# A change to a kernel

A Trainium2 kernel in Tile. Each change is traced through the code before it is run; then its result is given, and at the end why.

## The inputs

From the reference program:

~~~python
D_MODEL = 1024
BATCH = 1
SEQ = 512
DEPTH = 2
N_META = 16
HEAD_DIM = 64
D_MIX = D_MODEL
GROUP_W = D_MIX // 4
N_HEADS = GROUP_W // HEAD_DIM
D_FF = 4 * D_MODEL
RET_CHUNK = 64
GLA_CHUNK = 16
ROPE_BASE = 10000.0
RWKV_DECAY_RANK = 64
RWKV_A_RANK = 64
RWKV_V_RANK = 32
RWKV_G_RANK = 160
S5_CH = 16
S5_GROUPS = GROUP_W // S5_CH
S5_STATE = 64
NORM_EPS = 1e-6
RWKV_LN_EPS = 64e-5
RET_COLS = 4 * GROUP_W
HGRN_COLS = 4 * GROUP_W
RWKV_SPLITS = (GROUP_W, GROUP_W, GROUP_W, RWKV_DECAY_RANK, RWKV_A_RANK, RWKV_G_RANK)
RWKV_COLS = sum(RWKV_SPLITS)
S5_COLS = GROUP_W
N_IN = RET_COLS + HGRN_COLS + RWKV_COLS + S5_COLS
kernel_name = 'hybrid_parallel_heads_ret_hgrn2_rwkv7_s5'
_first_inputs = setup_inputs
_narrow_inputs = setup_inputs
~~~

The reference program's inputs, by name, type and shape:

~~~text
x: float32 [1, 512, 1024]
meta_tokens: float32 [16, 1024]
norm_mix_g: float32 [2, 1024]
w_in: float32 [2, 1024, 3360]
hgrn_lb_logits: float32 [2, 256]
hgrn_norm_g: float32 [2, 64]
rwkv_mu: float32 [2, 1056]
rwkv_w0: float32 [2, 256]
rwkv_w_up: float32 [2, 64, 256]
rwkv_a0: float32 [2, 256]
rwkv_a_up: float32 [2, 64, 256]
rwkv_g_up: float32 [2, 160, 256]
rwkv_k_k: float32 [2, 256]
rwkv_k_a: float32 [2, 256]
rwkv_r_k: float32 [2, 4, 64]
rwkv_ln_w: float32 [2, 256]
rwkv_ln_b: float32 [2, 256]
rwkv_v0: float32 [1, 256]
rwkv_v_down: float32 [1, 256, 32]
rwkv_v_up: float32 [1, 32, 256]
s5_a_re: float32 [2, 16, 64]
s5_a_im: float32 [2, 16, 64]
s5_log_dt: float32 [2, 16]
s5_b_re: float32 [2, 16, 64, 16]
s5_b_im: float32 [2, 16, 64, 16]
s5_c_re: float32 [2, 16, 16, 64]
s5_c_im: float32 [2, 16, 16, 64]
s5_d: float32 [2, 256]
s5_glu_w: float32 [2, 256, 256]
s5_glu_b: float32 [2, 256]
w_out: float32 [2, 1024, 1024]
norm_ffn_g: float32 [2, 1024]
w_ffn_up: float32 [2, 1024, 4096]
w_ffn_down: float32 [2, 4096, 1024]
norm_f_g: float32 [1024]
~~~

## The kernel

This version passes the check below. Parts that the changes do not touch are left out, as marked.

~~~python
import math, contextlib, numpy as np
import concourse.bass as bass
import concourse.tile as tile
from concourse import mybir
F32=mybir.dt.float32; F32R=mybir.dt.float32r; U8=mybir.dt.uint8; I32=mybir.dt.int32
AF=mybir.ActivationFunctionType; ALU=mybir.AluOpType
T=528; NM=16; PADT=48; TP=576
def consts():
    c={}
    c['ident']=np.eye(128,dtype=np.float32)
    c['onesb']=np.kron(np.eye(2),np.ones((64,64))).astype(np.float32)
    s=np.arange(64)
    rho=(s[:,None]<=s[None,:]); al=(s[:,None]<s[None,:])
    c['gmask']=np.tile(np.concatenate([rho,al],1),(2,1)).astype(np.float32)
    m1=(s[:,None]//32==s[None,:]//32)&(s[:,None]%32<16)&(s[None,:]%32>=16)
    c['m1']=np.tile(m1,(2,1)).astype(np.float32)
    rows=np.arange(12)
    c['dmask']=np.repeat((rows[:,None]//4==np.arange(3)[None,:]),64,1).astype(np.float32)
    f=np.arange(128); w=np.arange(64)
    c['hmask']=np.stack([(f[:,None]//(2*m)==w[None,:]//m)&((f[:,None]//m)%2==0) for m in (1,2,4,8,16,32)],1).astype(np.float32)
    c['causal']=(f[:,None]<=f[None,:]).astype(np.float32)
    half=32
# ... lines 23 to 29 left out
    c['cs']=np.stack([cs,sn],1).astype(f32)
    g=np.ones((128,3,8)); e=np.ones((128,3,8))
    for si,(t0,C,L) in enumerate(LSEGS):
        for u in range(2*C):
            for h in range(2):
                p=-(t0+L*(u%C)+np.arange(L)+1.0)*lg[2*(u//C)+h]
                g[:L,si,2*u+h]=np.exp(p); e[:L,si,2*u+h]=64e-6*np.exp(2*p)
    c['gtab']=g.astype(f32); c['etab']=e.astype(f32)
    c['ind']=np.stack([((rows[:,None]%4)//2==a)&(rows[:,None]%2==f[None,:]//64) for a in range(2)],1).astype(np.float32)
    return c
SEGS=((0,3),(3,6),(6,9))
C05=float(np.float32(math.exp(-0.5)))
class Env:
    pass
import heapq, collections
STEP=1; WARM=6500.0; LEAST=3200.0; SWITCH=.092; KEEP=1.5; WCOLS=256; WCOST=.112; WSAFE=.4; FLB=2; NPRE=3; TURNS=10; NPS=[3,3,1,1]
class _Engine:
    def __init__(s,eng,name,sched): s.eng=eng; s.name=name; s.sched=sched
    def __getattr__(s,op):
        f=getattr(s.eng,op)
        def g(*a,**k): s.sched.record(s.name,op,f,a,k)
        return g
class _Op:
    __slots__=("e","op","f","a","k","deps","pre","cost","succ","ready","cols","nbytes","chain","label","pri","order","mode","at")
TICK=10.24/3
def _box(x):
    sh=x.tensor.shape; st=[1]*len(sh)
    for i in range(len(sh)-2,-1,-1): st[i]=st[i+1]*sh[i+1]
    o=x.offset; dims=[(s,n) for s,n in x.ap if n>1 and s]
    hi=o+sum(s*(n-1) for s,n in dims)
    lo=[]; r=o
    for s in st: lo.append(r//s); r%=s
    up=list(lo)
    for s,n in dims:
        d=next((i for i in range(len(st)) if s%st[i]==0 and sh[i]>1),None)
        if d is None or up[d]+s//st[d]*(n-1)>=sh[d]: return (o,hi,None)
        up[d]+=s//st[d]*(n-1)
    return (o,hi,tuple(zip(lo,up)))
def _meet(a,b):
    if a[0]>b[1] or b[0]>a[1]: return False
    if a[2] is None or b[2] is None: return True
    return all(p<=w and v<=q for (p,q),(v,w) in zip(a[2],b[2]))
def _within(a,b):
    if a==b: return True
    if a[2] is None or b[2] is None: return False
    return all(v<=p and q<=w for (p,q),(v,w) in zip(a[2],b[2]))
class Sched:
    def __init__(s,tc):
        s.tc=tc; nc=s.nc=tc.nc
        s.clk={n:.57 for n in ("tensor","vector","scalar","gpsimd","sync")}; s.queue=(.57,0.0); s.recent=[]; s.tiling=(None,None); s.bank={}; s.tag={}; s.idle=None
        s.prev={}; s.tags={}; s.psum=set(); s.done={}; s.label=''; s.pri=None; s.after=set()
        s.start()
        for n in s.clk: setattr(s,n,_Engine(getattr(nc,n),n,s))
    def __getattr__(s,n): return getattr(s.nc,n)
    def start(s): s.ops=[]; s.wr={}; s.rd={}; s.users={}; s.first={}
    def tile(s,pool,pn,shape,dt,name,tag,bufs,psum=False):
        x=pool.tile(shape,dt,name=name,tag=tag,bufs=bufs)
        n=x.tensor.name
        if psum: s.psum.add(n); s.bank[n]=x; s.tag[n]=tag
        s.tags.setdefault((pn,tag),(bufs,[]))[1].append(n)
        return x
    def record(s,e,op,f,a,k):
        o=_Op(); o.e=e; o.op=op; o.mode=o.at=None; o.f=f; o.a=a; o.k=k; o.succ=[]; o.cols=o.nbytes=0; o.ready=0.0; o.chain=None; o.label=s.label; o.pri=s.pri
        if s.pri is not None: s.pri+=1
        out=k["out"] if "out" in k else a[0]
        ins=[x for x in list(a)+list(k.values()) if hasattr(x,"tensor") and x is not out]
        n=1
        for d in out.shape[1:]: n*=d
        price(o,out,ins,n)
        i=len(s.ops); deps=set()
        if op=="matmul":
            t=(out.tensor.name,out.offset)
            if k.get("start"): s.first[t]=i
            else: o.chain=s.first.get(t)
        if op=="matmul" and not k.get("start") or op=="copy_predicated": ins.append(out)
        for x,w in [(y,0) for y in ins]+[(out,1)]:
            t=x.tensor.name
            b=(0,1<<40,((0,1<<40),)) if t in s.psum else _box(x)
            W=s.wr.setdefault(t,[]); R=s.rd.setdefault(t,[])
            for c,j in W:
                if j!=i and _meet(b,c): deps.add(j)
            if w:
                for c,j in R:
                    if j!=i and _meet(b,c): deps.add(j)
                s.wr[t]=[(c,j) for c,j in W if not _within(c,b)]+[(b,i)]
                s.rd[t]=[(c,j) for c,j in R if j==i or not _within(c,b)]
            else: R.append((b,i))
            u=s.users.setdefault(t,[])
            if not u or u[-1]!=i: u.append(i)
            o.ready=max(o.ready,s.done.get(t,0.0))
        o.deps=deps; o.order=s.after-deps; s.ops.append(o)
    def run(s,key,back=False):
        ops=s.ops; N=len(ops)
        clk={e:0.0 for e in s.clk} if back else dict(s.clk); hw,dma=(0.0,0.0) if back else s.queue; mode,place=s.tiling; recent=collections.deque(s.recent); act=sum(x for _,x in recent); idle=[0]*N
        ready={e:[] for e in clk}; late={e:[] for e in clk}
        left=[len(o.succ if back else o.pre) for o in ops]; at=[0.0 if back else o.ready for o in ops]; T=[0.0]*N; Z=[0.0]*N
        push=heapq.heappush; pop=heapq.heappop
        for i,o in enumerate(ops):
            if not left[i]: push(late[o.e],(at[i],i))
        for _ in ops:
            t=1e18
            for x in clk:
                p=late[x]; r=ready[x]
                while p and p[0][0]<=clk[x]:
                    i=pop(p)[1]; push(r,(key[i],i))
                u=clk[x] if r else p[0][0] if p else 1e18
                if u<t: t=u; e=x
            p=late[e]; r=ready[e]
            while p and p[0][0]<=t:
                i=pop(p)[1]; push(r,(key[i],i))
            if e!="tensor" or back: i=pop(r)[1]; o=ops[i]; c=o.cost
            else:
                x=r[0]
                if ops[x[1]].mode!=mode:
                    y=min((y for y in r if y[0]<x[0]+KEEP and ops[y[1]].mode==mode),default=None)
                    if y is not None: x=y
                if x is r[0]: pop(r)
                else: r.remove(x); heapq.heapify(r)
                i=x[1]; o=ops[i]; c=o.cost
                if s.idle is not None:
                    p=clk[e]; n=0
                    while n<32:
                        while recent and recent[0][0]<p-TICK: act-=recent.popleft()[1]
                        if p+WCOST<=t:
                            if act<WARM: recent.append((p,WCOLS)); act+=WCOLS; n+=1
                            p+=WCOST
                            continue
                        while recent and recent[0][0]<t-TICK: act-=recent.popleft()[1]
                        if act>=LEAST: break
                        recent.append((t,WCOLS)); act+=WCOLS; n+=1; t+=WCOST; p=t
                    idle[i]=n
                    if n: mode=(128,128)
                if o.mode!=mode: c+=SWITCH
                elif o.at is not None and o.at!=place: c=c/2+.006
                mode=o.mode; place=o.at
                recent.append((t,o.cols)); act+=o.cols
            T[i]=t
            if o.nbytes:
                clk[e]=t+.06
                if back: hw=max(hw,t)+max(o.cost,o.nbytes/360e3); z=hw+.65
                else: hw=max(hw,t)+o.cost; z=dma=max(dma,hw+(.784 if e=="scalar" else .65))+o.nbytes/360e3
            else:
                z=clk[e]=t+c
            Z[i]=z
            for j,l in (o.pre if back else o.succ):
                if z+l>at[j]: at[j]=z+l
                left[j]-=1
                if not left[j]: push(late[ops[j].e],(at[j],j))
        return T,Z,(clk,(hw,dma),(mode,place),list(recent),idle)
    def flush(s,turns=0):
        ops=s.ops
        last={}
        for (pn,tag),(bufs,names) in s.tags.items(): last.setdefault(pn,[]).extend(names[-bufs:])
        for (pn,tag),(bufs,names) in s.tags.items():
            for q,t in enumerate(names):
                if t not in s.users: continue
                if q>=bufs: before=[names[q-bufs]]
                else: before=last.get(pn-1,[]) if isinstance(pn,int) else []
                mine=set(s.users[t]); old=set(i for x in before for i in s.users.get(x,[])); at=max([s.done.get(x,0.0) for x in before],default=0.0)
                for i in s.users[t]:
                    if not ops[i].deps&mine: ops[i].deps|=old; ops[i].ready=max(ops[i].ready,at)
        for o in ops: o.pre=[(j,lat(ops[j],o)) for j in o.deps]+[(j,-1e9) for j in o.order]
        for i,o in enumerate(ops):
            for j,l in o.pre: ops[j].succ.append((i,l))
        chain=lambda x: [o.pri-1e9 if o.pri is not None else x[i if o.chain is None else o.chain] for i,o in enumerate(ops)]
        best=None; key=list(range(len(ops)))
        def attempt(key,n):
            nonlocal best
            for it in range(n):
                if it: key=chain([-z for z in s.run([-z for z in Z],True)[1]])
                T,Z,state=s.run(key); m=max(Z)
                if best is None or m<max(best[1]): best=T,Z,state
        attempt(key,1)
        if turns:
            best=None; attempt(chain([-z for z in s.run([-z for z in s.run(key)[1]],True)[1]]),turns)
        T,Z,(s.clk,s.queue,s.tiling,s.recent,idle)=best
        for t in s.users: s.done[t]=max(Z[i] for i in s.users[t])
        for k,i in s.keep_warm(T,idle):
            if k is None: o=ops[i]; e=o.e; x=o.f(*o.a,**o.k)
            else: e="tensor"; x=s.nc.tensor.matmul(s.bank[k][:,:WCOLS],s.idle[:,:128],s.idle[:,:WCOLS],start=True,stop=True)
            if e in s.prev: s.tc.add_manual_dep(x.ins,s.prev[e].ins.name,mybir.DependencyInfo(mybir.DependencyClass.NoSync,mybir.DependencyReason.DATA),reason="order")
            s.prev[e]=x
        s.start()
    def keep_warm(s,T,idle):
        ops=s.ops; order=sorted((t,i) for i,t in enumerate(T))
        first={}
        for t,i in order:
            o=ops[i]
            if o.e=="tensor":
                n=(o.k["out"] if "out" in o.k else o.a[0]).tensor.name
                if n not in first: first[n]=t
        free={}
        for (pn,tag),(bufs,names) in s.tags.items():
            if names[0] not in s.psum: continue
            for q,n in enumerate(names):
                if n in first:
                    old=names[q-bufs] if q>=bufs else None
                    free[n]=0.0 if old is None else s.done.get(old,0.0)
        by={}
        for n in free: by.setdefault(s.tag[n],[]).append((first[n],n))
        for x in by.values(): x.sort()
        out=[]; at=dict.fromkeys(by,0)
        for t,i in order:
            if idle[i]:
                for g,x in by.items():
                    while at[g]<len(x) and x[at[g]][0]<t: at[g]+=1
                f,n=min(((free[x[at[g]][1]],x[at[g]][1]) for g,x in by.items() if at[g]<len(x)),default=(1e9,None))
                p=t-WCOST*idle[i]
                for _ in range(idle[i]):
                    if f+WSAFE<=p: out.append((n,i))
                    p+=WCOST
            out.append((None,i))
        return out
AFTER={"vector":.07,"scalar":.05,"tensor":.165,"gpsimd":.0}
WAIT={"vector":.034,"scalar":.035,"tensor":.054,"gpsimd":.079,"sync":.02}
def lat(p,c):
    if p.nbytes: return .92
    if p.e=="tensor" and c.e=="tensor": return 0.0
    return AFTER[p.e]+(.104 if p.e==c.e=="vector" else .092 if p.e==c.e=="scalar" else WAIT[c.e])
def price(o,out,ins,n):
    e=o.e; op=o.op; d=lambda x: math.prod(x.shape[1:])
    if op=="dma_start":
        flat=all(all(p[0]==q[0]*q[1] for p,q in zip(x.ap[1:],x.ap[2:])) for x in (out,ins[0]))
        o.nbytes=4*n*out.shape[0]; o.cost=.457 if flat or out.shape[0]<64 and out.space!=ins[0].space else .63; return
    if e=="tensor":
        up=lambda x: 32 if x<=32 else 64 if x<=64 else 128
        start=lambda x: x.offset//math.prod(x.tensor.shape[1:])
        K=ins[0].shape[0]; M=out.shape[0]; o.mode=(up(K),up(M)); o.at=(start(ins[0]),start(out)) if min(o.mode)<128 else None
        w=.0045+M/1200.0
        if op=="transpose": o.cols=n*K/128.0; o.cost=w
        elif ins[0].dtype==F32R: o.cols=n*K/128.0; o.cost=max(w,n/2250.0+.004)
        else: o.cols=2*n*K/128.0; o.cost=max(2*w,n/600.0+.003)
        return
    ps=any(str(x.space).endswith(bass.MemoryType.PSUM) for x in ins)
    n=max([n]+[d(x) for x in ins])
    if e=="vector":
        if op=="tensor_tensor_scan": o.cost=.06+n*.00213
        elif op=="copy_predicated": o.cost=.06+n*.00143
        elif op=="reciprocal": o.cost=.11+n*.0063
        elif op in ("tensor_scalar","tensor_copy"): o.cost=.115+n*(.00104 if ps else .0006)
        else: o.cost=.135+n*.00103 if ps else .1+n*.00112
    elif e=="scalar": o.cost=.14+n*.00084+.06*(len(ins)>1)
    elif op=="memset": o.cost=.06+n*.00083
    elif o.k.get("op")==ALU.pow: o.cost=.19+.2035*n
    elif op=="tensor_copy": o.cost=.4+n*.00065
    else: o.cost=.37+n*(.00157 if o.k.get("op")==ALU.subtract else .00205)
def c4(x):
    return x.rearrange("p a (c t) -> p a c t",t=64)
def fl2(x):
    return x.rearrange("p u t -> p (u t)")
def fl(x):
    return x.rearrange("p a c t -> p a (c t)")
def head_rsqrt(E,tag,sq,k,nm,mx,t,u):
# ... lines 283 to 285 left out
    for c in range(k):
        for a in range(2):
            nc.tensor.matmul(p[:,c,a],sq[:,a,64*c:64*c+64],E.onesb[:,0::64],start=True,stop=True)
    nc.vector.tensor_scalar(out=t,in0=p.rearrange("p c a h -> p (c a h)"),scalar1=mx,scalar2=None,op0=ALU.max)
    nc.gpsimd.tensor_tensor(out=t,in0=t,in1=E.mhalf[0:64,0:4*k],op=ALU.pow)
    yield
# ... lines 292 to 296 left out
    for a in range(2):
        q=E.ps([128,64*k],f"hq{a}"+nm,tag)
        nc.tensor.matmul(q,E.ind[:4*k,a],u.rearrange("p c t -> p (c t)"),start=True,stop=True)
        r.append(q)
    return r
def tm_norm(E,po,P,eps,nm,center,tg,scale=1.0/64):
# ... lines 303 to 319 left out
def back(E,tag,xs,pt,n,nm):
    t=E.ps([128,n],f"bk{pt}{tag}{nm}",tag)
    for e,P,x in xs:
        E.nc.tensor.transpose(t[:,e:e+P],x[:P,128*pt:128*pt+128],E.ident[:P,:P])
    return t
LSEGS=((0,1,16),(16,2,128),(272,2,128))
def units(x,L):
    return x.rearrange("p a (c t) -> p (a c) t",t=L)
def tmajor(E,tag,src,L,nm):
    U=src.shape[1]
    p=E.ps([L,U,128],"tm"+nm,tag)
    for u in range(U): E.nc.tensor.transpose(p[:,u],src[:,u],E.ident)
    return p
def lin_attn(E,tag,sg,si,AT,Q,K,v,ds,tot,S,scale,eps,tk,tx,ty):
# ... lines 334 to 338 left out
    xf=x.rearrange("p u h d -> p (u h) d")
    if ds is not None:
        nc.gpsimd.tensor_tensor(out=xf,in0=v.rearrange("p u (h d) -> p (u h) d",h=2),in1=ds.unsqueeze(2).to_broadcast([L,2*U,64]),op=ALU.mult)
    yield
    p=E.ps([128,U,64],"kv"+sg,tag)
    for u in range(U):
        if si==2 and u%2: continue
        for hp in range(2):
            q=slice(64*hp,64*hp+64)
            mm(p[q,u],kt[:,u,q],v[:,u,q],start=True,stop=True)
    pv=p.rearrange("p (a c) d -> p a c d",a=2)
    for hp in range(2):
        q=slice(64*hp,64*hp+64)
        if si==0: nc.scalar.copy(S[q,0,:,hp],pv[q,:,0])
        else:
            for c in range(2 if si==1 else 1):
                if tot is None: TT(out=S[q,i0+c+1,:,hp],in0=S[q,i0+c,:,hp],in1=pv[q,:,c],op=ALU.add)
                else:
                    for a in range(2):
# ... lines 358 to 363 left out
    pf=po.rearrange("p u h d -> p (u h) d")
    if ds is None: nc.scalar.copy(xf,pf)
    else: TT(out=xf,in0=pf,in1=xf,op=ALU.add)
    vv=E.sb([128,2*U],"nv"+sg,"nv"+sg[0],1)[:L]
# ... lines 368 to 376 left out
def gated(E,tag,sg,si,x,g,out):
    nc=E.nc
    t0,C,L=LSEGS[si]; U=2*C
    g_,gz=g
    nc.scalar.activation(g_,gz,AF.Tanh,scale=0.5)
    nc.vector.scalar_tensor_tensor(out=g_,in0=g_,scalar=1.0,in1=gz,op0=ALU.add,op1=ALU.mult)
    p=E.ps([128,2,C*L],"bk"+sg,tag)
    for u in range(U): nc.tensor.transpose(p[:,u//C,L*(u%C):L*(u%C)+L],x[:,u].rearrange("p h d -> p (h d)"),E.ident[:L,:L])
    for a in range(2): out(a,t0,C*L,p[:,a],g_[:,a])
    yield
def states(E,tag,sg,S,k):
    if S is None:
        S=E.sb([128,k+1,2,64],f"S{sg}",tag)
        E.nc.gpsimd.memset(S[:,0],0.0)
    else: E.nc.scalar.copy(S[:,0],S[:,k])
    return S
def hgrn(E,load,par,out,layer,tag="hg"):
    nc=E.nc
    TT=nc.vector.tensor_tensor; STT=nc.vector.scalar_tensor_tensor; TS=nc.vector.tensor_scalar; ACT=nc.scalar.activation
    mm=nc.tensor.matmul
    S=E.sb([128,4,2,2,64],f"Sh{layer}","Sh"); nc.gpsimd.memset(S,0.0)
    A={}; Bd={}
# ... lines 399 to 401 left out
    for si,(t0,C,L) in enumerate(LSEGS):
# ... lines 403 to 406 left out
        Q=load("q",si,"h0"); f_=load("f",si,"h1"); v=load("i",si,"h2")
# ... lines 408 to 414 left out
        F=f_
# ... lines 416 to 418 left out
        QK=st("QK","h4")
        nc.gpsimd.tensor_tensor(out=QK,in0=Q,in1=K,op=ALU.mult)
        TT(out=Q,in0=Q,in1=F,op=ALU.mult)
        AT=A[L]; B=Bd[L]
# ... lines 423 to 425 left out
        def bd(m):
            for hp in range(2):
                q=slice(64*hp,64*hp+64)
                nc.scalar.copy(B[q,:,hp].rearrange("p u (b t) -> p u b t",t=m),Qu.rearrange("p u (b z t) -> p u b z t",z=2,t=m)[q,:,:,1])
# ... lines 430 to 432 left out
        while m<L:
            half=m==64; R=64 if half else L; nb=L//(2*m)
            if li: bd(m); yield
            P=E.ps([R,2*U,L//2],f"lv{m}{sg}",tag)
# ... lines 437 to 442 left out
            N=2*n//(2*m)
# ... lines 444 to 457 left out
        def fin(si=si,sg=sg,x=x,n=n):
            yield
            g=(E.sb([128,2,n],"g"+sg,"h1"),load("g",si,"h3"))
            yield from gated(E,tag,sg,si,x,g,lambda a,t0,w,o,g: out(a,t0,w,o,par['ng'],g))
        if si==0: first=fin()
        else:
            if si==1: yield from first
            yield from fin()
def ret(E,load,cs,out,layer,tag="mx"):
    nc=E.nc
    TT=nc.vector.tensor_tensor; STT=nc.vector.scalar_tensor_tensor; ACT=nc.scalar.activation
    mm=nc.tensor.matmul
    S=E.sb([128,4,2,2,64],f"Sr{layer}","s6"); nc.gpsimd.memset(S,0.0)
    for si,(t0,C,L) in enumerate(LSEGS):
# ... lines 472 to 478 left out
        for nm,ta,tb_ in (("q","s1","s2"),("k","s3","s10")):
            qk.append((load(nm,si,ta),load(nm+"s",si,tb_)))
        yield
        vt=E.sb([128,U,128],"tv"+sg,"s8")[:L]
# ... lines 483 to 487 left out
        Q,K=units(qk[0][0],L),units(qk[1][0],L)
        AT=E.sb([L,U,2,L],"AT"+sg,"s5")
        yield
        for u in range(U):
            P=[E.ps([L,L],f"rs{hp}{u}{sg}",tag) for hp in range(2)]
# ... lines 493 to 500 left out
def rwkv(E,load,par,wts,out,layer,vfirst,tag="rw"):
    nc=E.nc
    TT=nc.vector.tensor_tensor; STT=nc.vector.scalar_tensor_tensor; TS=nc.vector.tensor_scalar; ACT=nc.scalar.activation
    mm=nc.tensor.matmul; V=nc.vector
    c3=lambda x:x.rearrange("p a (c t) -> p (a c) t",t=64)
    def dims(i):
        c0,c1=SEGS[i]
        k=c1-c0; sg=f"L{layer}c{c0}"
        def st(shape,nm,tg=None,bufs=1): return E.sb(shape,f"{nm}_{sg}",tg or "R"+nm,bufs)
        return c0,k,64*k,64*c0,sg,4*k,2*k,st
    at=dict(early=0,rest=0,main=0,fin=0); X_={}; Y_={}
    def early():
        for sn in range(len(SEGS)):
# ... lines 514 to 537 left out
            W=st([128,2*k,65],"W")
# ... lines 539 to 549 left out
    def main():
        Zs=None
        for sn in range(len(SEGS)):
# ... lines 553 to 559 left out
            wl=st([128,2*k,1],"wl"); nc.gpsimd.tensor_copy(wl,W[:,:,64:65])
            for hp,q in enumerate(ha):
                STT(out=rv[q,:,1+hp,:],in0=c3(kk)[q],scalar=-1.0,in1=W[q,:,0:64],op0=ALU.mult,op1=ALU.mult)
                TT(out=bv[q,:,hp,:],in0=c3(aa)[q],in1=Wi[q],op=ALU.mult)
            TT(out=rav[:,:,:,0,:],in0=c4(r),in1=W[:,:,1:65].rearrange("p (a c) t -> p a c t",a=2),op=ALU.mult)
            TT(out=kx,in0=kx,in1=g_,op=ALU.mult)
            for hp,q in enumerate(ha): TT(out=bv[q,:,1-hp,:],in0=c3(kx)[q],in1=Wi[q],op=ALU.mult)
            yield
            Gm=st([128,k,4,128],"Gm")
            Gh=Gm.rearrange("p c (a h) t -> p c a h t",h=2)
            Gf=Gm.rearrange("p c h t -> p (c h) t")
            for pt in range(2):
                G=[E.ps([128,k,128],f"G{hp}{pt}{sg}",tag) for hp in range(2)]
# ... lines 573 to 578 left out
            sa=E.scr[layer][c0//3]; sd=E.sd
            for hp,q in enumerate(ha): nc.sync.dma_start(sa[:,hp::2],Gf[q,hp::2,64:128])
            X=st([4*nb,16,16],"X")
            for b in range(4):
# ... lines 583 to 588 left out
            if layer>0:
# ... lines 590 to 604 left out
                TT(out=zv,in0=vf,in1=zv,op=ALU.add)
            for hp,q in enumerate(ha): nc.scalar.copy(rv[q,:,2-hp,:],c3(zv)[q])
            bo=st([128,2,n],"bo")
            for p in range(2):
# ... lines 609 to 657 left out
            A1=st([128,H,64],"A1"); X1=st([128,H,64],"X1"); E2=st([128,H,64],"E2")
            for hp,q in enumerate(ha):
                TT(out=A1[q],in0=Gf[q,hp::2,64:128],in1=E.m1[q].unsqueeze(1).to_broadcast([64,H,64]),op=ALU.mult)
            yield
            Uu=st([128,H,64],"Uu","Rbkp"); Tat=st([128,H,64],"Tat")
            def each(nm,w,x,y):
                px=E.ps([128,H,w],nm+sg,tag)
                for j in range(nb): mm(px[ha[j%2],j//2],x(ha[j%2],j),y(ha[j%2],j//2),start=True,stop=True)
                return px
            nc.scalar.copy(X1,each("px",64,lambda q,j: A1[q,j//2],lambda q,j: Dm[q,j]))
            yield
            DX=st([128,H,32],"DX","Ru"); lo=[slice(64*hp,64*hp+32) for hp in range(2)]; hi=[slice(64*hp+32,64*hp+64) for hp in range(2)]
# ... lines 670 to 687 left out
            for c in range(k):
                S=E.ps([128,2,64],f"S{c}{sg}",tag)
                for pt in range(2):
                    for q in ha: mm(S[q,pt],Tat[q,2*c+pt],Zs[q,c,pt],start=True,stop=True)
                for hp,q in enumerate(ha): TT(out=tav[q,c,:,64*hp:64*hp+64],in0=S[q],in1=Uu[q,2*c:2*c+2],op=ALU.add)
                yield
                zp=E.ps([128,2,64],f"zp{c}{sg}",tag)
# ... lines 695 to 708 left out
                if r0 or c==k-1:
                    P=r0+64
                    xs.append((64*(c+1)-P,P,tm_norm(E,[x[:P] for x in po],P,64e-5,f"rw{c}{sg}",True,tag)))
                yield
            Y_[sn]=(xs,bo); at["main"]=sn+1
    def fin():
        for sn in range(len(SEGS)):
            nc.label=f'rf{sn}'
            c0,k,n,o0,sg,nb,H,st=dims(sn)
# ... lines 718 to 736 left out
def dve_exp(nc,out,x,w):
    V=nc.vector
    k,r,ki=w
    V.tensor_scalar(out=r,in0=x,scalar1=-87.0,scalar2=88.0,op0=ALU.max,op1=ALU.min)
    V.tensor_scalar(out=k,in0=r,scalar1=LOG2E,scalar2=12582912.0,op0=ALU.mult,op1=ALU.add)
    V.tensor_scalar(out=k,in0=k,scalar1=12582912.0,scalar2=None,op0=ALU.subtract)
# ... lines 743 to 751 left out
def dve_sincos(nc,s,c,x,w):
    V=nc.vector
# ... lines 754 to 756 left out
    P=2*math.pi
# ... lines 758 to 775 left out
def cmul(V,or_,oi,ar,ai,br,bi,t):
    V[0].tensor_tensor(out=or_,in0=ar,in1=br,op=ALU.mult)
    V[0].tensor_tensor(out=t[0],in0=ai,in1=bi,op=ALU.mult)
    V[1].tensor_tensor(out=oi,in0=ar,in1=bi,op=ALU.mult)
    V[1].tensor_tensor(out=t[1],in0=ai,in1=br,op=ALU.mult)
    V[0].tensor_tensor(out=or_,in0=or_,in1=t[0],op=ALU.subtract)
    V[1].tensor_tensor(out=oi,in0=oi,in1=t[1],op=ALU.add)
NCH=132
def s5_small(E,sb,lre,lim,ldt):
    nc=E.nc; V=nc.vector
    def st(nm,dt=F32): return sb([128,16],"s5"+nm,"s5"+nm,1,dt)
    TT=lambda o,a,b,op: V.tensor_tensor(out=o,in0=a,in1=b,op=op)
# ... lines 788 to 803 left out
    for j in range(9):
        c2,s2=(ph,mag) if j==0 else (st(f"c2{j}"),st(f"s2{j}"))
        V.scalar_tensor_tensor(out=s2,in0=s,scalar=2.0,in1=c,op0=ALU.mult,op1=ALU.mult)
        TT(c2,c,c,ALU.mult); TT(t0,s,s,ALU.mult); TT(c2,c2,t0,ALU.subtract)
        us.append((c2,s2)); c,s=c2,s2
    return dict(a=(ar,ai),z=(zr,zi),m4=m4,u4=us[2:])
HG=4
MATS=(("CT",[128,2,4,2,64],"s5"),("WN",[128,2,4,2,64],"s6"),("M1",[128,4,2,64],"s7"),("P",[128,2,4,132],"s8"))
def s5_mats(E,sb,sm,bc,l,hf,tag="mx"):
# ... lines 813 to 815 left out
    def st(nm,sh,tg): return sb(sh,nm+sg,tg)
    sh=[128,HG,16]
    tm_=st("tm",[128,2,HG,16],"s0"); t=(tm_[:,0],tm_[:,1])
    W=[st("Wr",[128,HG,7,16],"s1"),st("Wi",[128,HG,7,16],"s2")]
    for x in W: G.memset(x[:,:,4:],0.0)
    br,bi,cr,ci=[bc[:,i,bs] for i in range(4)]
    B=lambda x: x[:,sl].unsqueeze(2).to_broadcast(sh)
# ... lines 823 to 832 left out
    C=[st("Cr",[128,HG,4,16],"s3"),st("Ci",[128,HG,4,16],"s10")]
# ... lines 834 to 838 left out
    CT=st("CT",[128,2,HG,2,64],"s5"); WN=st("WN",[128,2,HG,2,64],"s6"); M1=st("M1",[128,HG,2,64],"s7")
# ... lines 840 to 858 left out
    H=st("H",[64,HG,2,16],"s11"); nc.scalar.copy(H.rearrange("p g a c -> p g (a c)"),p)
# ... lines 860 to 864 left out
    P=st("P",[128,2,HG,NCH],"s8")
    G.memset(P[:,0,:,0:1],1.0); G.memset(P[:,1,:,0:1],0.0)
    tb=st("tb",[128,2,HG,64],"s11")
    b=1; j=0
    while b<NCH:
        w=min(b,NCH-b)
        u=[x[:,sl].unsqueeze(2).to_broadcast([128,HG,w]) for x in sm['u4'][j]]
        cmul(M_,P[:,0,:,b:b+w],P[:,1,:,b:b+w],P[:,0,:,:w],P[:,1,:,:w],u[0],u[1],[tb[:,0,:,:w],tb[:,1,:,:w]])
# ... lines 873 to 875 left out
def s5(E,sm,bc,par,wts,out,l,mats=None,tag="mx"):
    nc=E.nc; V=nc.vector; mm=nc.tensor.matmul; ACT=nc.scalar.activation; G=nc.gpsimd
    TT=V.tensor_tensor; STT=V.scalar_tensor_tensor
    du=E.s5d[l]
    for hf in range(2):
        sg=f"s{l}{hf}"; nc.label=f"s5{hf}"
        sl=slice(8*l+HG*hf,8*l+HG*hf+HG); bs=slice(HG*hf,HG*hf+HG)
        def st(nm,sh,tg): return E.sb(sh,nm+sg,tg)
        if mats is None: CT,WN,M1,P=yield from s5_mats(E,E.sb,sm,bc,l,hf)
        else:
            CT,WN,M1,P=[st(nm,sh,tg) for nm,sh,tg in MATS]
            for x,y in zip((CT,WN,M1,P),mats[hf]): nc.sync.dma_start(x,y)
        yield
        U=st("U",[128,HG,NCH],"s10")
# ... lines 890 to 893 left out
        M=lambda x,gt: x[:,gt].rearrange("p a c -> p (a c)")
        I=[st("Ir",[128,HG,NCH],"s11"),st("Ii",[128,HG,NCH],"s12")]
# ... lines 896 to 902 left out
        J=[st("Jr",[128,HG,NCH],"s1"),st("Ji",[128,HG,NCH],"s2")]; t=st("tt",[128,HG,NCH],"s3")
# ... lines 904 to 910 left out
        Y=I
# ... lines 912 to 914 left out
        X=[st("Xr",[128,HG,NCH+1],"s1"),st("Xi",[128,HG,NCH+1],"s2")]
# ... lines 916 to 958 left out
D=1024; KT=8; FF=4096
_PCOLS={}
def _layout():
    off=0
    for l in range(2):
        for nm,w in (("nmg",8),("nfg",8),("mu",9),("w0",2),("a0",2),("k_k",2),("k_a",2),("r_k",2),("ln_w",2),("ln_b",2),("v0",2),("lbl",2),("ng",1),("d",2),("glub",2)):
            _PCOLS[nm,l]=(off,w); off+=w
    _PCOLS["fg",0]=(off,8); off+=8
    return off
NPAR=_layout()
def _pack_params(I,np):
    P=np.zeros((128,NPAR),np.float32)
    cols=lambda v:v.reshape(-1,128).T
    def put(nm,l,a):
        o,w=_PCOLS[nm,l]; P[:a.shape[0],o:o+a.shape[1]]=a
    for l in range(2):
# ... lines 975 to 981 left out
        put("ng",l,np.tile(I['hgrn_norm_g'][l],2).reshape(128,1))
    put("fg",0,cols(I['norm_f_g']))
    return P
_CC={}
def _pack_consts(np):
    c=consts(); off=0; parts=[]
    for nm in c:
        if nm=="cs": continue
        a=c[nm]; w=int(np.prod(a.shape[1:]))
        _CC[nm]=(off,a.shape); off+=w
        b=np.zeros((128,w),np.float32); b[:a.shape[0]]=a.reshape(a.shape[0],w)
        parts.append(b)
    return np.ascontiguousarray(np.concatenate(parts,1))
def _inputs(I,np):
    I={k:np.asarray(v) for k,v in I.items()}
    A={}
# ... lines 998 to 1022 left out
    A['s5b']=bc.reshape(128,4,2,128).transpose(2,0,1,3).reshape(2,128,512)
    return {k:np.ascontiguousarray(v) for k,v in A.items()}
PROJ="wa k r v s hq hf hi g0 g1 rq rk rv hg rg".split()
WORD=[[[int(z) for z in x] for x in y.split()] for y in "6 02 4,6 02 4".split(",")]
FIRST=3
def _tiles():
    at=dict(wa=2816,k=2304,v=2560,r=2048,g0=2944,s=3104,hq=1024,hf=1280,hi=1536,hg=1792,rq=0,rk=256,rv=512,rg=768)
    return [at[n]+128*i for n in PROJ if n!="g1" for i in range(1 if n in ("wa","g0") else 2)]
HALF=((0,272),(272,528))
RWP=dict(wa=(6,1,128),k=(2,2,128),v=(4,2,128),r=(0,2,128),g0=(7,1,128),g1=(8,1,32))
def build(tc,A,o_ap):
    nc=Sched(tc)
    V=nc.vector; ACT=nc.scalar.activation; mm=nc.tensor.matmul
    TT=V.tensor_tensor; STT=V.scalar_tensor_tensor; TS=V.tensor_scalar
    E=Env(); E.nc=nc
    with tc.tile_pool(name="kp",bufs=1) as kp, tc.tile_pool(name="ps",bufs=1,space=bass.MemoryType.PSUM) as pp:
        np_=[0]; nps=dict(zip(("hv","rw","hg","mx"),NPS))
        def ps(shape,nm,tag):
            t=nc.tile(pp,'ps',[128,512],F32,nm,tag,nps[tag],True)
            n=1
            for s in shape[1:]: n*=s
            v=t[:shape[0],:n]
            if len(shape)==3: v=v.rearrange("p (a b) -> p a b",a=shape[1])
            if len(shape)==4: v=v.rearrange("p (a b c) -> p a b c",a=shape[1],b=shape[2])
            return v
        E.ps=ps
        def keep(shape,nm,tag=None,bufs=1,dt=F32): return nc.tile(kp,'kp',shape,dt,nm,tag or nm,bufs)
        def pooled(pool):
            np_[0]+=1; q=np_[0]; return lambda shape,nm,tag,bufs=1,dt=F32: nc.tile(pool,q,shape,dt,nm,tag,bufs)
        class Weights:
            def __init__(s,jobs,n):
                s.p=[(src[:,4*i:4*i+4],m) for src,m in jobs for i in range(src.shape[1]//4)]
                s.at_={}; s.raw={}; s.hl={}; s.at=0; s.n=0
                for j in range(n): s.load(j)
            def load(s,j):
                if j<len(s.p):
                    src,m=s.p[j]
                    s.at_[j]=len(nc.ops); s.raw[j]=keep([128,4,m],f"wr{j}","wraw",3)
                    nc.sync.dma_start(s.raw[j],src)
            def ahead(s):
                j=s.n; s.n+=1
                if j<len(s.p):
                    m=s.p[j][1]; raw=s.raw.pop(j)
                    if j<len(s.p)-8: hi=keep([128,4,m],f"wh{j}","whi",3,F32R); lo=keep([128,4,m],f"wl{j}","wlo",3,F32R)
                    else: hi,lo=[x[:,:4*m].rearrange("p (a m) -> p a m",a=4) for x in pair(f"w{j}","x")]
                    ACT(hi,raw,AF.Copy)
                    V.tensor_tensor(out=lo,in0=raw,in1=hi.bitcast(F32),op=ALU.subtract)
                    s.hl[j]=(hi,lo)
                    if j: s.load(j+2)
            def take(s,n=2):
                while s.n<s.at+3: s.ahead()
                j=s.at; s.at+=n
                return j
        def heavy(w,xs,n0,n1,nm,m=128,order=range(8),step=STEP,last=False):
            q=ps([m,n1-n0],"p"+nm,"hv")
            order=list(order)
            for i,k in enumerate(order):
                if w+i//4>=WS.n: WS.ahead()
                xh,xl=xs[k]; hi,lo=WS.hl[w+k//4]; j=k%4
                mm(q,hi[:,j],xh[:,n0:n1],start=i==0,stop=False)
                mm(q,hi[:,j],xl[:,n0:n1],start=False,stop=False)
                mm(q,lo[:,j],xh[:,n0:n1],start=False,stop=i==len(order)-1)
                if last and i%4==3: WS.hl.pop(w+i//4); WS.ahead()
                if step and i%step==step-1: yield
            return q
        def part(w,i,xs,ks,n0,n1,nm,last):
            q=ps([128,n1-n0],"p"+nm,"hv")
            for j,k0 in enumerate(ks):
                hi,lo=WS.hl[w+j]
                for k in range(2):
                    xh,xl=xs[k0+k]; c=2*k+i
                    mm(q,hi[:,c],xh[:,n0:n1],start=j+k==0,stop=False)
                    mm(q,hi[:,c],xl[:,n0:n1],start=False,stop=False)
                    mm(q,lo[:,c],xh[:,n0:n1],start=False,stop=j+1==len(ks) and k==1)
                    if last and k==1: WS.hl.pop(w+j); WS.ahead()
            return q
        def together(*g):
            g=[[x,None,''] for x in g]
            while g:
                for x in list(g):
                    while x[1] is None or x[1]():
                        nc.label=x[2]
                        try: x[1]=next(x[0])
                        except StopIteration: g.remove(x); break
                        x[2]=nc.label
        def now(g):
            while True:
                try: next(g)
                except StopIteration as e: return e.value
        def split(src,hi,lo,scale=None,eng=None):
            if scale is None:
                ACT(hi,src,AF.Copy)
                (eng or V).tensor_tensor(out=lo,in0=src,in1=hi.bitcast(F32),op=ALU.subtract)
            else:
                ACT(hi,src,AF.Copy,scale=scale)
                STT(out=lo,in0=src,scalar=scale,in1=hi.bitcast(F32),op0=ALU.mult,op1=ALU.subtract)
        def pair(nm,tag,pool=None):
            return tuple(nc.tile(pool or kp,'p'+tag,[128,T],F32R,f"x{s}{nm}",tag+s,8) for s in "hl")
        class Stat:
            def __init__(s,nm,sb,t0=0,t1=T):
                s.nm=nm; s.acc=None; s.sb=sb; s.n=0; s.t0=t0; s.w=t1-t0
                s.bs=88 if s.w==T else 128; s.nb=s.w//s.bs; s.tg="" if s.w>256 else str(t0)
            def add(s,x):
                q=s.sb([128,s.w],f"sq{s.nm}",f"sq{s.tg}",2); s.n+=1
                if s.nm=="n0" and s.n%2==0: nc.gpsimd.tensor_tensor(out=q,in0=x,in1=x,op=ALU.mult)
                else: ACT(q,x,AF.Square)
                if s.acc is None: s.acc=q
                else:
                    a=s.sb([128,s.w],f"sa{s.nm}",f"sa{s.tg}",2)
                    TT(out=a,in0=s.acc,in1=q,op=ALU.add); s.acc=a
# ... lines 1133 to 1150 left out
        def pc(nm,l):
            o,w=_PCOLS[nm,l]; return par[:,o:o+w]
# ... lines 1153 to 1155 left out
        E.scr=[[nc.dram_tensor(f"sa{l}{i}",[64,12,64],F32,kind="Internal").ap() for i in range(3)] for l in range(2)]
        E.sd=nc.dram_tensor("sd",[2,12,64,64],F32,kind="Internal").ap()
        E.s5d=[[nc.dram_tensor(f"s5d{l}{i}",[256,4,NCH],F32,kind="Internal").ap() for i in range(2)] for l in range(2)]
        E.zd=[]
        for l in range(2):
            d={}
            for nm,m,w in [("wa",128,1),("k",128,2),("v",128,2),("r",128,2),("g0",128,1),("g1",32,1)]+[("h"+c,128,2) for c in "qfig"]+[("r"+c,128,2) for c in ("q","k","v","g","qs","ks")]:
                d[nm]=nc.dram_tensor(f"zd{nm}{l}",[m,w,T],F32,kind="Internal").ap()
# ... lines 1164 to 1172 left out
        hD=nc.dram_tensor("hD",[D,T],F32,kind="Internal").ap()
        X=[]
        with tc.tile_pool(name="ip",bufs=1) as ip:
# ... lines 1176 to 1196 left out
        def drv(nm,l,src,a,b):
            o,w=_PCOLS[src,l]
            t=keep([128,w],f"{nm}{l}"); TS(out=t,in0=par[:,o:o+w],scalar1=a,scalar2=b,op0=ALU.mult,op1=ALU.add)
            return t
# ... lines 1201 to 1228 left out
        for l in range(2):
            O=[None]*KT
            with contextlib.ExitStack() as es:
                mps=contextlib.ExitStack()
                mp=mps.enter_context(tc.tile_pool(name=f"mp{l}",bufs=1))
# ... lines 1234 to 1238 left out
                def zs(w,nm):
                    zn[0]+=1
                    return early([128,w],nm,f"hh{zn[0]%2}")
                def proj(dst,m=128,perm=False):
                    w=WS.take()
                    for (n0,n1) in HALF:
                        p=yield from heavy(w,X,n0,n1,f"i{l}_{w}_{m}_{n0}",m,last=n0>0)
                        if perm:
                            TT(out=dst[:,:,n0//4:n1//4],in0=p.rearrange("p (n s) -> p s n",s=4),in1=rstd[:m,n0:n1].rearrange("p (n s) -> p s n",s=4),op=ALU.mult)
                        else:
                            if l==0 and w<2*NPRE: nc.scalar.copy(dst[:,n0:n1],p); p=dst[:,n0:n1]
                            V.tensor_tensor(out=dst[:,n0:n1],in0=p,in1=rstd[:m,n0:n1],op=ALU.mult)
# ... lines 1251 to 1253 left out
                def shifted(nm,a,mi,m=128):
                    t=zs(1+T,f"zs{l}{mi}")
                    nc.gpsimd.memset(t[:m,0:1],0.0)
                    yield from proj(t[:m,1:],m)
                    d=early([128,T],f"zl{l}{mi}","hh2")
                    ACT(d[:m],t[:m,:T],AF.Copy,scale=rp[l]['mu'][:m,mi:mi+1])
                    STT(out=d[:m],in0=t[:m,1:],scalar=rp[l]['omu'][:m,mi:mi+1],in1=d[:m],op0=ALU.mult,op1=ALU.add)
                    nc.sync.dma_start(zd[nm][:,a],d[:m])
                def loader(zd_,pre):
                    def load(nm,c0,tg,two=1,m=128):
                        k=3; n=64*k; o0=64*c0
                        t=sb([m,2,k,64] if two else [m,n],f"{pre}{nm}{l}c{c0}",tg)
                        v=fl(t) if two else t
                        lead=max(PADT-o0,0)
                        if lead: nc.gpsimd.memset(v[:,:,:lead] if two else v[:,:lead],0.0)
                        src=zd_[nm][:,:,o0+lead-PADT:o0+n-PADT]
                        nc.sync.dma_start(v[:,:,lead:] if two else v[:,lead:],src if two else src[:,0])
                        return t
                    return load
                def lload(pre):
                    def load(nm,si,tg):
                        t0,C,L=LSEGS[si]
                        t=sb([128,2,C*L],f"{pre}{nm}z{l}c{si}",tg)
                        nc.sync.dma_start(t,zd[pre+nm][:,:,t0:t0+C*L])
                        return t
                    return load
                def seg(o0,n):
                    a=max(PADT-o0,0)
                    return a, o0+a-PADT, n-a
                def odst(kt):
                    if O[kt] is None: O[kt]=pair(f"o{l}{kt}","x")
                    return O[kt]
                OF={}; sn=[0]
                EARLY={4:336,5:336,2:272,3:272}
                def stage(kt,t0,w):
                    if t0>=EARLY.get(kt,0):
                        sn[0]+=1
                        return sb([128,256],f"of{l}s{sn[0]}",f"ofr{kt//2}")[:,:w]
                    if kt not in OF: OF[kt]=early([128,T],f"of{l}{kt}",f"hh{kt+2}")
                    return OF[kt][:,t0:t0+w]
                def put(kt,f,t0,w):
                    def do():
                        oh,ol=odst(kt)
                        split(f,oh[:,t0:t0+w],ol[:,t0:t0+w],eng=nc.gpsimd)
                    do()
                def out_rw(pt,o0,n,s2,pg):
                    a,t0,w=seg(o0,n)
                    f=stage(4+pt,t0,w)
                    TT(out=f,in0=s2[:,a:a+w],in1=pg[:,a:a+w],op=ALU.mult)
                    put(4+pt,f,t0,w)
                def mk_out(k0):
                    def out_m(pt,t0,w,o,sc,g):
                        f=stage(k0+pt,t0,w)
                        STT(out=f,in0=o,scalar=sc,in1=g,op0=ALU.mult,op1=ALU.mult)
                        put(k0+pt,f,t0,w)
                    return out_m
                def out_s5(pt,q,y):
                    STT(out=q,in0=q,scalar=1.0,in1=y,op0=ALU.add,op1=ALU.mult)
                    v=q.rearrange("p (t n) -> p t n",t=4)
                    oh,ol=odst(6+pt)
                    oh=oh.rearrange("p (n t) -> p t n",t=4); ol=ol.rearrange("p (n t) -> p t n",t=4)
                    ACT(oh,v,AF.Copy,scale=.25)
                    STT(out=ol,in0=v,scalar=.25,in1=oh.bitcast(F32),op0=ALU.mult,op1=ALU.subtract)
                done=set()
                def g_proj(names):
                    for nm in names:
# ... lines 1320 to 1334 left out
                        done.add(nm)
                def ld(pre): return loader({k[len(pre):]:v for k,v in zd.items() if k.startswith(pre)},pre)
                def s5_all():
                    bc=None
                    if l==0:
                        bc=early([128,4,8,16],f"bc{l}","hh3"); nc.after={WS.at_[14]}; nc.sync.dma_start(bc,A['s5b'][l].rearrange("p (i g c) -> p i g c",i=4,g=8)); nc.after=set()
                    wts['glu']=A['glu'][l]
                    yield from s5(E,E.sm5,bc,sp[l],wts,out_s5,l,E.s5m if l else None)
                    done.add("S5")
# ... lines 1344 to 1359 left out
                def wout(g,each=None):
                    nc.label=f'wo{g[0]}'
                    for u in range(4):
                        w=WS.take(len(g))
                        for i in range(2):
                            m=2*u+i
                            for (n0,n1) in halves:
                                p=part(w,i,O,g,n0,n1,f"o{l}_{g[0]}_{m}_{n0}",last=i==1 and n1==T)
                                TT(out=h[m][:,n0:n1],in0=p,in1=h[m][:,n0:n1],op=ALU.add)
                            if each: each(m)
                for g in WORD[l][:-1]: wout(g)
                mps.close()
                fp=es.enter_context(tc.tile_pool(name=f"fp{l}",bufs=1))
# ... lines 1373 to 1375 left out
                def x2(m):
                    X2.append(pair(f"f{l}{m}","y",fp))
                    split(h[m][:,t0:],X2[m][0][:,t0:],X2[m][1][:,t0:],scale=pc("nfg",l)[:,m:m+1])
                    st2.add(h[m][:,t0:])
                wout(WORD[l][-1],x2)
                r2=st2.rstd(squared=True)
                def mats1():
                    bc=sb([128,4,8,16],"bc1","bc"); nc.sync.dma_start(bc,A['s5b'][1].rearrange("p (i g c) -> p i g c",i=4,g=8))
                    E.s5m=[]
                    for hf in range(2):
                        ts=yield from s5_mats(E,sb,E.sm5,bc,1,hf)
                        d=[nc.dram_tensor(f"s5m{nm}{hf}",sh,F32,kind="Internal").ap() for nm,sh,tg in MATS]
                        for x,y in zip(d,ts): nc.sync.dma_start(x,y)
                        E.s5m.append(d)
                side=mats1() if l==0 else iter(())
                def final(i):
                    n0,n1=ends[i]
                    rstd=st3[i].rstd(r=sb([128,T],f"rl{i}","rl",2))
                    for k in range(0,KT,2):
                        t_=sb([128,2,n1-n0],f"out{k}{i}","out",4)
                        for j in range(2):
                            STT(out=t_[:,j],in0=h[k+j][:,n0:n1],scalar=pc("fg",0)[:,k+j:k+j+1],in1=rstd[:,n0:n1],op0=ALU.mult,op1=ALU.mult)
                        nc.sync.dma_start(o_ap[128*k:128*k+256,n0-NM:n1-NM].rearrange("(a p) t -> p a t",a=2),t_)
# ... lines 1399 to 1401 left out
                for b in range(4):
# ... lines 1403 to 1417 left out
                    G=[[(m,halves)] for m in range(KT)]
# ... lines 1419 to 1441 left out
                X=Xn
                if l:
                    nc.flush()
def kernel(**inputs):
# ... lines 1446 to 1450 left out
    A=_inputs(inputs,_np)
    nc=_bacc.Bacc("TRN2",target_bir_lowering=False,num_devices=1)
    arrays={}; aps={}
    for n,a in A.items():
        arrays[f"in_{n}"]=a
        aps[n]=nc.dram_tensor(f"in_{n}",a.shape,_mybir.dt.from_np(a.dtype),kind="ExternalInput").ap()
    o=nc.dram_tensor("out_0",(D,T-NM),_mybir.dt.float32,kind="ExternalOutput").ap()
# ... lines 1458 to 1463 left out
~~~

## The check

Each version is built for the chip and then run in the instruction-level simulator with its race detector on. The run must end, and the outputs must be finite and agree with the reference within bounds. A version can fail by a data race, a semaphore race, a deadlock, NaN or inf, wrong values, a read of memory that it has not written, or a refusal by the build. The simulator fills memory that was never written with NaN and refuses most reads of bytes that still belong to an earlier tile. Tile gives a tile its slot at its first write; tiles of one tag take their slots in the order in which the code first writes them, while other ready work may be reordered; a deadlock over slots is found when the kernel is built.

## Change 1, to the kernel above

~~~diff
--- before.py
+++ after.py
@@ -42,7 +42,7 @@
 class Env:
     pass
 import heapq, collections
-STEP=1; WARM=6500.0; LEAST=3200.0; SWITCH=.092; KEEP=1.5; WCOLS=256; WCOST=.112; WSAFE=.4; FLB=2; NPRE=3; TURNS=10; NPS=[3,3,1,1]
+STEP=1; WARM=6500.0; LEAST=3200.0; SWITCH=.1; DRAIN=.05; KEEP=1.5; WCOLS=256; WCOST=.112; WSAFE=.4; FLB=2; NPRE=3; TURNS=10; NPS=[3,3,1,1]
 class _Engine:
     def __init__(s,eng,name,sched): s.eng=eng; s.name=name; s.sched=sched
     def __getattr__(s,op):
@@ -143,24 +143,27 @@
                 if ops[x[1]].mode!=mode:
                     y=min((y for y in r if y[0]<x[0]+KEEP and ops[y[1]].mode==mode),default=None)
                     if y is not None: x=y
+                o=ops[x[1]]
+                if o.at is not None and o.mode==mode and o.at==place:
+                    y=min((y for y in r if y[0]<x[0]+KEEP and ops[y[1]].mode==mode and ops[y[1]].at!=place),default=None)
+                    if y is not None: x=y
                 if x is r[0]: pop(r)
                 else: r.remove(x); heapq.heapify(r)
                 i=x[1]; o=ops[i]; c=o.cost
+                if o.mode!=mode: c+=SWITCH+(DRAIN if place is not None else 0.0)
                 if s.idle is not None:
-                    p=clk[e]; n=0
+                    p=clk[e]; n=0; w=WCOLS*max(o.mode[0],64)/128.0; d=WCOST if o.at is None else WCOST/2+.002
                     while n<32:
                         while recent and recent[0][0]<p-TICK: act-=recent.popleft()[1]
-                        if p+WCOST<=t:
-                            if act<WARM: recent.append((p,WCOLS)); act+=WCOLS; n+=1
-                            p+=WCOST
+                        if p+d<=t:
+                            if act<WARM: recent.append((p,w)); act+=w; n+=1
+                            p+=d
                             continue
                         while recent and recent[0][0]<t-TICK: act-=recent.popleft()[1]
                         if act>=LEAST: break
-                        recent.append((t,WCOLS)); act+=WCOLS; n+=1; t+=WCOST; p=t
+                        recent.append((t,w)); act+=w; n+=1; t+=d; p=t
                     idle[i]=n
-                    if n: mode=(128,128)
-                if o.mode!=mode: c+=SWITCH
-                elif o.at is not None and o.at!=place: c=c/2+.006
+                if o.mode==mode and o.at is not None and o.at!=place: c=c/2+.006
                 mode=o.mode; place=o.at
                 recent.append((t,o.cols)); act+=o.cols
             T[i]=t
@@ -206,7 +209,9 @@
         for t in s.users: s.done[t]=max(Z[i] for i in s.users[t])
         for k,i in s.keep_warm(T,idle):
             if k is None: o=ops[i]; e=o.e; x=o.f(*o.a,**o.k)
-            else: e="tensor"; x=s.nc.tensor.matmul(s.bank[k][:,:WCOLS],s.idle[:,:128],s.idle[:,:WCOLS],start=True,stop=True)
+            else:
+                K,M=i[0]; e="tensor"; p=K*(i[1]%(128//K)); q=M*(i[1]%(128//M))
+                x=s.nc.tensor.matmul(s.bank[k][q:q+M,:WCOLS],s.idle[p:p+K,:M],s.idle[p:p+K,:WCOLS],start=True,stop=True)
             if e in s.prev: s.tc.add_manual_dep(x.ins,s.prev[e].ins.name,mybir.DependencyInfo(mybir.DependencyClass.NoSync,mybir.DependencyReason.DATA),reason="order")
             s.prev[e]=x
         s.start()
@@ -234,10 +239,10 @@
                 for g,x in by.items():
                     while at[g]<len(x) and x[at[g]][0]<t: at[g]+=1
                 f,n=min(((free[x[at[g]][1]],x[at[g]][1]) for g,x in by.items() if at[g]<len(x)),default=(1e9,None))
-                p=t-WCOST*idle[i]
-                for _ in range(idle[i]):
-                    if f+WSAFE<=p: out.append((n,i))
-                    p+=WCOST
+                m=ops[i].mode; d=WCOST if ops[i].at is None else WCOST/2+.002; p=t-d*idle[i]; m=(max(m[0],64),max(m[1],64))
+                for j in range(idle[i]):
+                    if f+WSAFE<=p: out.append((n,(m,j)))
+                    p+=d
             out.append((None,i))
         return out
 AFTER={"vector":.07,"scalar":.05,"tensor":.165,"gpsimd":.0}
~~~

### Trace

1. Hunks in order.
- Constants: `SWITCH` .092 to .1, new `DRAIN=.05`; both enter only the cost model.
- `run`: a second pick among ready TensorE ops prefers the same `mode` with another `at`; filler width `w` and duration `d` depend on the op; `if n: mode=(128,128)` goes. Touches `T`, `Z`, `idle`, `recent`.
- `flush`: the filler matmul becomes `s.bank[k][q:q+M,:WCOLS]` from `s.idle[p:p+K,:M]` and `s.idle[p:p+K,:WCOLS]`. Touches PSUM tags hv, rw, hg, mx (`NPS=[3,3,1,1]`, eight banks) and SBUF `s.idle`.
- `keep_warm`: the entry `(n,i)` becomes `(n,(m,j))`, with `m` clamped to at least 64 on both sides.

2. Does the new pick break a dependency? `y` is drawn from `r`, which receives an op only after `if not left[j]: push(...)`, so every predecessor was already scheduled, and only after its `at` time is at most `t`. Data edges have `z+l` later than the producer's start. Emission is `sorted((t,i) ...)`, so producers are still emitted first. An accumulating matmul reads `out` (`ins.append(out)`), and a PSUM tile is boxed whole (`b=(0,1<<40,...)`), so each write to a tile depends on the previous write to it. Two groups in one tile therefore keep program order, and `start=True` stays first. Slot reuse edges (`ops[i].deps|=old`) are untouched.

3. Names: `place` comes from `mode,place=s.tiling`; `o.at!=place` compares tuples or None. In `flush`, `i[0]` and `i[1]` are read only in the `else` branch, where `i` is `(m,j)`; real ops keep `(None,i)`. The rebinding of `n`, `m`, `p` in `keep_warm` does not leak into `T` or `order`. The loop `while n<32` advances `p` by `d`, either .112 or .058, or breaks, so it ends.

4. Filler operands by mode, with `p=K*(j%(128//K))`, `q=M*(j%(128//M))`:

| m | j=0 | j=1 | j=2 | j=31 |
|---|---|---|---|---|
| (128,128) | p0 q0 | p0 q0 | p0 q0 | p0 q0 |
| (64,64) | p0 q0 | p64 q64 | p0 q0 | p64 q64 |
| (64,128) | p0 q0 | p64 q0 | p0 q0 | p64 q0 |
| (128,64) | p0 q0 | p0 q64 | p0 q0 | p0 q64 |

Modes with a 32 are lifted to 64. Shapes: stationary `[K,M]`, moving `[K,256]`, output `[M,256]` fp32, 1 KiB of a 2 KiB bank. Both inputs start at `p`, the output at `q`, all 0 or 64, which are legal tile positions. Reads lie inside `s.idle[:,:256]`, the region the old filler read on all 128 partitions. The lines that create `s.idle` are left out.

5. Does a filler leave data or written-bits that a real op inherits? `first[n]` is the time of the first TensorE op on tile `n`, and the pointer skips tiles with `x[at[g]][0]<t`, so the filler precedes the tile's first real write. A real op with `start=True` clears its own quadrants and overwrites. With a half-height filler, 64 partitions may stay unwritten. A reader of those would need rows the real matmul skips: `lin_attn` skips `si==2 and u%2`, but then reads only `c in range(1)`, which is u=0 and u=2. The old filler was emitted only when `idle[i]` was nonzero, so no printed reader can count on it. Closed for the printed lines.

6. Slot order: the filler is the first write of the next unwritten tile of its tag, after `f+WSAFE<=p`, where `f` is the end of the slot's earlier owner. With the shorter `d`, `p=t-d*idle[i]` is still at most `t`, so all users of the old owner are emitted before the filler. No cycle over slots arises from this line.

7. Row tiles in one bank. All fillers of one op use a single `n`, chosen once before `for j in range(idle[i])`, so they write one bank back to back on TensorE with only a NoSync order edge. The Trainium skill, page "PSUM — Partial Sum Buffer", states that different column tiles may write one bank together, but different row tiles may not unless software synchronises them, and that two writes from different row tiles of one tiling mode into one bank and quadrant raise the collision error. The Trainium skill, page "TensorE: Matmul & The Clock Gate", states that matmuls on distinct row groups run concurrently, starting a few ns apart; ordered start and end does not keep them from overlapping. The old filler was always a full (128,128) matmul, with no row tile.

8. Case (64,64): j=0 is rows 0-63 into partitions 0-63, j=1 rows 64-127 into 64-127. Same bank, quadrants 0-1 against 2-3: disjoint, the same diagonal layout as `mm(p[q,u],...)` in `main`'s `S[q,pt]`. A following real op on that tile could still be off-diagonal: `kv` has `kt[:,u,q]` starting at row 0 with output at 64; for si=0, K=16 gives mode (32,64), and a filler j=1 at rows 64-127 writes partitions 64-127 of the same bank if `n` is that tile. Possible, schedule-dependent.

9. Case (64,128): j=0 is row tile 0 writing partitions 0-127, columns 0-255; j=1 is row tile 64 writing the very same bytes. Two row tiles, one bank, all four quadrants, nothing between them but queue order. Do such ops exist? `head_rsqrt` has `mm(q,E.ind[:4*k,a],u,...)` with K=12, M=128: mode (32,128), lifted to (64,128). `back` and `gated` transpose `x[:P,...]` into 128 partitions with P=64 or L=16; `G` and `rs` are split into separate tiles per `hp`, K=64, M=128, which shows the kernel keeping row tiles apart in exactly this mode. These ops wait on vector or gpsimd chains, so TensorE idles before them: a 1 µs gap at `d=.058` with `act<WARM` gives 17 fillers. Any two consecutive j that pass `f+WSAFE<=p` form the pair. Even one filler with odd j followed by a row-0 real matmul into tile `n` does. The condition needs `s.idle` set, which happens in unprinted lines, and a free bank.

10. Case (128,64): p stays 0, q alternates: column tiles on disjoint partitions, allowed.

11. Weighing. The reordering keeps every data and slot edge (steps 2, 6), operands are legal (step 4), and filler data is overwritten (step 5). The fault is step 9: alternating row tiles writing identical PSUM bytes without a semaphore. It depends on the computed schedule, but dozens of (32 or 64,128) ops per layer follow idle gaps, so it is close to certain; step 8 ranks below it. The forecast is a PSUM bank conflict between TensorE row tiles, reported as a data race at the first such filler pair.

Verdict before the run: it fails with a data race (chance of passing: 22 in 100).

### Result

The version failed with a data race.

~~~text
PsumBankConflict: PSUM bank conflict (core 0): PE WRITE(pi0_38_128_272_324) and the earlier PE WRITE(pi0_38_128_272_324) both use PSUM bank 1, partitions 0-31, and nothing orders them: the earlier instruction is PE instruction #1333 and engine PE is only synchronized with PE instructions through #1316. PSUM collision: two Tensor Engine matmuls from different row tiles (stationary operands at SBUF partitions 0 and 64, tiling mode 64x128) write the same PSUM bank quadrant (partitions 0-127 and 0-127) without ordering. The PE array runs different row tiles of one tiling mode concurrently; on trn2 this is NRT error 1004 (PSUM_COLLISION) at 4 or more fp32 columns per matmul and silently wrong sums at 1-2 columns.
Prior Instruction I-3532 :  PE Matmult out=[dt.float32@pi0_38_128_272_324_set:[[512, 128], [1, 256]]] in=[dt.bfloat16@zero_65_set:[[256, 64], [1, 256]], dt.bfloat16@zero_65_set:[[256, 64], [1, 128]]] start_tensor_calc=True stop_tensor_calc=True tile_size=(64, 128) tile_position=(0, 0) ldweights=False 
Current Instruction I-3533 :  PE Matmult out=[dt.float32@pi0_38_128_272_324_set:[[512, 128], [1, 256]]] in=[dt.bfloat16@zero_65_set+16384:[[256, 64], [1, 256]], dt.bfloat16@zero_65_set+16384:[[256, 64], [1, 128]]] start_tensor_calc=True stop_tensor_calc=True tile_size=(64, 128) tile_position=(64, 0) ldweights=False 
~~~

## Why change 1 failed

Another version passed the same check. Against the failing version (the hunks that bear on the fault; one other is left out):

~~~diff
--- before.py
+++ after.py
@@ -210,7 +210,7 @@
         for k,i in s.keep_warm(T,idle):
             if k is None: o=ops[i]; e=o.e; x=o.f(*o.a,**o.k)
             else:
-                K,M=i[0]; e="tensor"; p=K*(i[1]%(128//K)); q=M*(i[1]%(128//M))
+                K,M,p,q=i; e="tensor"
                 x=s.nc.tensor.matmul(s.bank[k][q:q+M,:WCOLS],s.idle[p:p+K,:M],s.idle[p:p+K,:WCOLS],start=True,stop=True)
             if e in s.prev: s.tc.add_manual_dep(x.ins,s.prev[e].ins.name,mybir.DependencyInfo(mybir.DependencyClass.NoSync,mybir.DependencyReason.DATA),reason="order")
             s.prev[e]=x
@@ -223,25 +223,22 @@
             if o.e=="tensor":
                 n=(o.k["out"] if "out" in o.k else o.a[0]).tensor.name
                 if n not in first: first[n]=t
-        free={}
-        for (pn,tag),(bufs,names) in s.tags.items():
-            if names[0] not in s.psum: continue
-            for q,n in enumerate(names):
-                if n in first:
-                    old=names[q-bufs] if q>=bufs else None
-                    free[n]=0.0 if old is None else s.done.get(old,0.0)
-        by={}
-        for n in free: by.setdefault(s.tag[n],[]).append((first[n],n))
-        for x in by.values(): x.sort()
-        out=[]; at=dict.fromkeys(by,0)
+        bufs,names=next(x for (pn,tag),x in s.tags.items() if tag=="hv" and x[1][0] in s.psum)
+        banks=[]
+        for q,n in enumerate(names):
+            if n in first: banks.append((first[n],0.0 if q<bufs else s.done.get(names[q-bufs],0.0),n,q%bufs))
+        banks.sort()
+        out=[]; at=0
         for t,i in order:
             if idle[i]:
-                for g,x in by.items():
-                    while at[g]<len(x) and x[at[g]][0]<t: at[g]+=1
-                f,n=min(((free[x[at[g]][1]],x[at[g]][1]) for g,x in by.items() if at[g]<len(x)),default=(1e9,None))
-                m=ops[i].mode; d=WCOST if ops[i].at is None else WCOST/2+.002; p=t-d*idle[i]; m=(max(m[0],64),max(m[1],64))
+                while at<len(banks) and banks[at][0]<t: at+=1
+                K,M=[max(x,64) for x in ops[i].mode]; d=WCOST if K==M==128 else WCOST/2+.002; p=t-d*idle[i]
+                x=banks[at:at+bufs]; x=x[:1] if K==128 else [y for r in (0,1) for y in x if y[3]==r]
+                if K==64 and len(x)<2: x=[]
                 for j in range(idle[i]):
-                    if f+WSAFE<=p: out.append((n,(m,j)))
+                    if x:
+                        _,f,n,_=x[j%len(x)]
+                        if f+WSAFE<=p: out.append((n,(K,M,K*(j%len(x)),M*(j//len(x)%(128//M)))))
                     p+=d
             out.append((None,i))
         return out
~~~

`keep_warm` picks one PSUM tile `n` before `for j in range(idle[i])`, and `flush` sets `p=K*(i[1]%(128//K))` and `q=M*(i[1]%(128//M))`. For `m=(64,128)`, even j gives p=0, odd j gives p=64, and q is always 0. I-3532 (`tile_position=(0, 0)`) and I-3533 (`(64, 0)`, offset 16384 = 64×256 elements of `zero_65`) therefore both write partitions 0-127, 256 columns, of `pi0_38_128_272_324` in bank 1, with only the NoSync edge between them.

The rule comes from the message and from the Trainium skill, page "PSUM — Partial Sum Buffer", which agree: different row tiles of one tiling mode may not write one bank and quadrant unsynchronised. Before the change every filler was 128×128, with no row tile.

The repair keeps the matmul line but takes `p` from the tuple. `_,f,n,_=x[j%len(x)]` and `K*(j%len(x))` use one index, so row tile 0 goes to the `hv` tile with `y[3]==0` and row tile 64 to the one with `y[3]==1`; `if K==64 and len(x)<2: x=[]` drops the fillers otherwise. This cures the overlap. By that page a chip is harmed too: at 256 columns, above the threshold of 4, it raises error 1004.

The trace in hindsight. Step 9 decided it: mode (64,128), row tiles 0 and 64, same bytes. The result settles its left-out conditions: `s.idle` is set and a bank was free.

Step 8 misplaces "`mm(p[q,u],...)` in `main`": that line is in `lin_attn`; the diagonal one is `mm(S[q,pt],...)`. Step 9's "`rs` ... M=128" fails for L=16, since `rs` is `[L,L]`; K=64 for `G` and `rs` rested on left-out lines. Step 11's "dozens" was a guess.

Step 8's second fault pairs modes (64,64) and (32,64), while the rule covers one tiling mode; not run. Step 9's odd-j filler before a row-0 real matmul has the same limit: the rule reaches it only where that matmul has the filler's own mode, so not for the (32,128) ops listed there, whose fillers are lifted to (64,128). The passing version lacks it and step 9's filler-then-real pair: fillers go only to `hv` tiles, whose printed matmuls span all rows.

To carry over. When a change makes consecutive matmuls alternate the start partition of their SBUF operands, tabulate row position against output tile and partitions for every tiling mode. Different row tiles of one mode that write the same PSUM bank and quadrant need separate banks or quadrants, or a wait or an explicit drain between them, even when the data is discarded.
